# A change to a kernel

A Trainium2 kernel in raw Bass. Each change is traced through the code before it is run; then its result is given, and at the end why.

## The inputs

From the reference program:

~~~python
D_MODEL = 1024
BATCH = 1
SEQ = 1024
DEPTH = 1
MIX_WIDTH = D_MODEL
RWKV_WIDTH = MIX_WIDTH // 2
RWKV_HEAD_DIM = 64
RWKV_HEADS = RWKV_WIDTH // RWKV_HEAD_DIM
RWKV_DECAY_LORA = 64
RWKV_AAA_LORA = 64
RWKV_GATE_LORA = 128
RWKV_GN_EPS = 64e-5
GLA_WIDTH = MIX_WIDTH - RWKV_WIDTH
GLA_HEADS = 4
GLA_DV = GLA_WIDTH // GLA_HEADS
GLA_DK = GLA_DV // 2
GLA_KEY_WIDTH = GLA_HEADS * GLA_DK
GLA_GATE_LORA = 16
GLA_GATE_TEMP = 16.0
GLA_CHUNK = 64
CONV_WIDTH = 3
PLE_DIM = 256
D_FF = -(-8 * D_MODEL // (3 * 256)) * 256
NORM_EPS = 1e-6
RWKV_SPLITS = (RWKV_WIDTH, 2 * RWKV_WIDTH, 3 * RWKV_WIDTH,
               3 * RWKV_WIDTH + 2 * RWKV_DECAY_LORA,
               3 * RWKV_WIDTH + 2 * RWKV_DECAY_LORA + RWKV_AAA_LORA)
RWKV_IN_WIDTH = RWKV_SPLITS[-1] + RWKV_GATE_LORA
GLA_SPLITS = (2 * GLA_KEY_WIDTH + GLA_WIDTH, 2 * GLA_KEY_WIDTH + 2 * GLA_WIDTH)
GLA_IN_WIDTH = GLA_SPLITS[-1] + 2 * GLA_GATE_LORA
IN_WIDTH = RWKV_IN_WIDTH + GLA_IN_WIDTH
GRID_W = 64
def setup_inputs(seed=0):
    out = dict(first_inputs(seed))
    for name, value in second_inputs(seed + 1).items():
        if name != "x":
            out[name + "_2"] = value
    return out
def setup_inputs(seed=0):
    import zlib
    import numpy as np
    out = dict(_drawn_inputs(seed))
    spreads = {}
    factors = {'rwkv_ln_b': 5.857,
     'gla_a_up': 3.0,
     'ple_gate_b': 8.0,
     'ctx_2': 6.264,
     'c_ctx_2': 3.003,
     'b_ada_2': 3.407,
     'norm1_g_2': 8.0,
     'norm2_g_2': 22.074,
     'dw_bias_2': 36.919,
     'conv_ln_g_2': 51.803,
     'conv_ln_b_2': 47.371,
     'rpb_2': 25.1,
     'final_g_2': 21.769}
    for name, (base, spread) in spreads.items():
        noise = np.random.default_rng([zlib.crc32(name.encode()), seed]).standard_normal(out[name].shape)
        drawn = base * np.exp(spread * noise) if base else spread * noise
        out[name] = __import__('jax').numpy.asarray(drawn.astype(out[name].dtype))
    for name, factor in factors.items():
        out[name] = (out[name] * factor).astype(out[name].dtype)
    return out
~~~

## The kernel

This version passes the check below. Parts that the changes do not touch are left out, as marked.

~~~python
import math
from contextlib import ExitStack
import numpy as np
import concourse.bass as bass
from concourse import mybir
F32 = mybir.dt.float32
F32R = mybir.dt.float32r
ALU = mybir.AluOpType
ACTF = mybir.ActivationFunctionType
AX = mybir.AxisListType
PART = 128
TOK = 1024
HALF = 512
D = 1024
DC = D // PART
CH = 64
NBLK = TOK // PART
# ... lines 18 to 23 left out
GLEV = LEVELS
# ... lines 25 to 27 left out
CTX = 256
HEADS = 8
GRID = 64
ROWS = TOK // GRID
WIN_R, WIN_C = 8, 16
RPB_R, RPB_C = 2 * WIN_R - 1, 2 * WIN_C - 1
# ... lines 34 to 37 left out
def constants():
# ... lines 39 to 53 left out
        ps, pq = pos[:, None], pos[None, :]
# ... lines 55 to 87 left out
    tok = np.arange(TOK)
# ... lines 89 to 102 left out
        self.sem, self.step, self.n, self.at = nc.alloc_semaphore(name), step, 0, {}
    def one(self, *name):
        self.n += 1
        if name:
            self.at[name] = self.n
        return self.sem, self.step
# ... lines 109 to 121 left out
    def wait_ge(self, *marks):
        for counter, n in marks:
            if counter.real and n > self.seen.get(counter, 0):
                self.seen[counter] = n
                self.e.wait_ge(counter.sem, n * counter.step)
# ... lines 127 to 130 left out
def two(x):
    return x.rearrange("p (h t) -> p h t", h=2)
def half(h):
    return slice(h * HALF, (h + 1) * HALF)
def blk(n):
    return slice(n * PART, (n + 1) * PART)
def rep(ap, n):
    return ap.unsqueeze(1).to_broadcast([ap.shape[0], n] + list(ap.shape[1:]))
def rep_mid(ap, n):
    return ap.unsqueeze(2).to_broadcast([ap.shape[0], ap.shape[1], n, ap.shape[2]])
def rep_last(ap, n):
    return ap.to_broadcast([ap.shape[0], ap.shape[1], n])
H01 = [slice(0, 64), slice(64, 128)]
class Columns:
    def __init__(self):
        self.rows, self.at, self.n = [], {}, 0
    def add(self, name, ap2d):
        self.at[name] = self.n
# ... lines 149 to 154 left out
class Kernel:
# ... lines 156 to 164 left out
        self.t_misc, self.t_h, self.t_st, self.t_in = (self.transfer(n) for n in ("t_misc", "t_h", "t_st", "t_in"))
# ... lines 166 to 175 left out
        self.ps = nc.alloc_psum_tensor("ps", [PART, 8, HALF], F32)
# ... lines 177 to 205 left out
        at = self.cols_at[name] + k
        return self.cols[0:rows, at:at + 1]
    def bank2(self, j, m=PART, w=HALF):
        return self.ps[0:m, 2 * (j % 2):2 * (j % 2) + 2, 0:w]
# ... lines 210 to 245 left out
        self.ident, self.ones = sb("ident", [PART, PART]), sb("ones", [PART, PART])
# ... lines 247 to 254 left out
    def plan_block1(self):
# ... lines 256 to 305 left out
        self.rp = sb("b_rp", [HEADS * RPB_R, PART])
# ... lines 307 to 311 left out
        put = self.put
# ... lines 313 to 330 left out
        self.XT, self.S = ([sb(n, [PART, LANES, CH]) for k in range(2)] for n in ("s_XT", "s_S"))
# ... lines 332 to 347 left out
    def put(self, kb, name, shape, dt=F32):
        self.room = self.r0 + int(1024 * kb)
        return self.sb(name, shape, dt)
    def plan_tail(self):
        put, wide, rows = self.put, [PART, DC, TOK], [PART, NBLK, D]
        hf, row = [PART, DC, HALF], [PART, D]
        self.o_w, self.o_wh, self.ys = put(32, "o_w", [PART, DC, D]), put(140, "o_wh", [PART, DC, D], F32R), put(172, "ys_h", wide, F32R)
        self.o_wl, self.ys_l = put(32, "o_wl", [PART, DC, D], F32R), put(0, "ys_l", wide, F32R)
        self.H = put(64, "H", rows)
# ... lines 357 to 369 left out
        self.Yc, self.VVe, self.q, self.qr = put(32, "Yc", [PART, 4, TOK]), put(48, "VVe", [PART, NBLK, RW]), put(64, "q", [PART, 4, TOK]), put(80, "qr", [PART, 4, TOK])
        self.hc = [put(80, "hc_h", [PART, DC, CTX], F32R), put(88, "hc_l", [PART, DC, CTX], F32R)]
        self.cw = [[put(at + 4 * k, "cw", row, dt) for k in range(2)] for at, dt in ((96, F32), (112, F32R), (104, F32R))]
        self.kr, self.cp = put(152, "kr", [PART, 4, TOK]), put(168, "cp", [PART, 4, TOK + TAPS - 1])
        self.glu, self.vcT = put(184.5, "glu", [PART, TOK]), put(201, "vcT", [PART, CTX])
        self.vT = [self.glu, put(188.5, "vT", [PART, TOK])]
        self.kc, self.vc, self.crow, self.swap = put(192.5, "kc", [PART, 4, CTX]), put(196.5, "vc", [PART, 2, RW]), put(192.5, "crow", [PART, 2, D]), put(200.5, "swap", [PART, PART])
# ... lines 377 to 385 stand in the diff
        self.hx2 = [(put(48, "hx2_h0", hf, F32R), put(184, "hx2_l0", hf, F32R)), (put(0, "hx2_h1", hf, F32R), put(16, "hx2_l1", hf, F32R))]
        self.hs4_b = [put(96 + 4 * t, "hs4_b", row) for t in range(4)]
        self.f2 = self.mlp_tiles(1, uw=112, ul=112, uh=120, dw=128, dl=128, dh=136, hh=64, hl=72)
        self.relu, self.relu2, self.g2_row, self.fg = put(80, "relu", [PART, TOK]), put(84, "relu2", [PART, TOK]), put(32, "g2_row", row), put(36, "fg", row)
        self.o_row = [put(40 + 4 * k, "o_row", row) for k in range(2)]
    def mlp_tiles(self, nb, **at):
        t = {}
# ... lines 393 to 457 left out
    def pool_program(self):
# ... lines 459 to 461 left out
        self.meet(self.pool, "gla_in")
        self.gla_scan_pool()
        self.meet(self.pool, "gla_out")
        for q in range(32, 96):
            self.ada_pool(q)
        self.rwkv_zero_pool()
        self.meet(self.pool, "rwkv_in")
# ... lines 469 to 477 stand in the diff
        self.mlp2_pool()
    def split_load_sp(self, tag, ring, blocks, j, low=None):
        sp, w = self.sp, blocks[j]
        if j >= 2:
            sp.wait_ge((low or self.dve)[tag, "wl", j - 2])
        kc, m = w.shape[0] // PART, w.shape[1]
        sp.e.dma_start(ring[0][j % 2][:, 0:kc * m].rearrange("p (c n) -> p c n", c=kc), w.rearrange("(c p) n -> p c n", p=PART)) \
            .then_inc(*self.t_w[j % 2].one(tag, "w", j))
    def third_load_sp(self, tag, ring, blocks, j):
# ... lines 487 to 489 left out
        kc, m = w.shape[0] // PART, w.shape[1]
        sp.e.dma_start(ring[0][j % 3][:, 0:kc * m].rearrange("p (c n) -> p c n", c=kc), w.rearrange("(c p) n -> p c n", p=PART)) \
# ... lines 492 to 518 left out
    def split_pe(self, tag, ring, blocks, x, evac, order, ready={}, after={}, low=None):
        pe, ps, begun = self.pe, self.ps, set()
        for j, h in order:
            kc, m = blocks[j].shape[0] // PART, blocks[j].shape[1]
            wh, wl = (ring[n][j % len(ring[n])][:, 0:kc * m].rearrange("p (c n) -> p c n", c=kc) for n in (1, 2))
# ... lines 524 to 528 left out
            for k in range(kc):
# ... lines 530 to 532 left out
                mm = pe.e.matmul(ps[0:m, 2 * (j % 2) + h, :], wl[:, k, :], xh, start=False, stop=(k == kc - 1))
# ... lines 534 to 546 left out
    def rsqrt_dve(self, tag, n, sums, op0, c0, op1=None, c1=None, src=None, dst=None):
        dve = self.dve
        v, y, t = (self.st[:, k, 0:n] for k in range(3))
        dve.wait_ge(*sums)
        dve.c.tensor_scalar(v, self.ps[:, 4, 0:n] if src is None else src, c0, c1, op0, op1 if op1 is not None else ALU.bypass).then_inc(*dve.one(tag, "v"))
        dve.wait_ge(self.act[tag, "sqrt"])
        dve.c.reciprocal(y, y).then_inc(*dve.one())
# ... lines 554 to 556 left out
        dve.c.tensor_tensor(y if dst is None else dst, y, t, ALU.mult).then_inc(*dve.one(tag, "y"))
# ... lines 558 to 561 left out
    def over_dve(self, tag, cols, tmp):
# ... lines 563 to 565 left out
        dve.c.tensor_copy(wide, cols.unsqueeze(3).to_broadcast([PART, nb, heads, PART // heads])).then_inc(*dve.one(tag, "wide"))
# ... lines 567 to 577 left out
    def setup_sp(self):
        sp = self.sp
        sp.e.dma_start(self.ident[:], self.i["k_ident"]).then_inc(*self.t_misc.one("ident"))
        sp.wait_ge(self.dve["zeroed"])
        for at, k, src in self.columns.rows:
            sp.e.dma_start(self.rows[at % PART:at % PART + k, at // PART, 0:src.shape[1]], src).then_inc(*self.t_misc.one("rows"))
        self.meet(sp, "setup")
    def setup_pe(self):
        pe = self.pe
        pe.wait_ge(self.t_misc["rows"])
# ... lines 588 to 611 left out
    def load_x_act(self):
        act = self.act
        for t in range(NBLK):
# ... lines 615 to 617 left out
            act.e.activation(two(self.ps[:, 6:8, :].rearrange("p a b -> p (a b)")), two(self.x_row[t % 3][:]), ACTF.Square,
                             accum_out=self.st[:, 0, t:t + 1]).then_inc(*act.one("x_sq", t))
            act.wait_ge(self.dve["x_w", t])
            self.part_act(self.xs[0][:, :, blk(t)], self.x_w[t % 2][:], "x_h", t)
    def load_x_dve(self):
        dve, at = self.dve, self.cols_at["norm_mix_pre"]
# ... lines 624 to 626 left out
        for t in range(NBLK):
# ... lines 628 to 630 left out
            dve.e.tensor_tensor(self.x_w[t % 2][:], self.ps[:, 2 * (t % 2):2 * (t % 2) + 2, :].rearrange("p a (b t) -> p (a b) t", t=PART),
                                rep_last(self.cols[:, at:at + DC].unsqueeze(2), PART), ALU.mult).then_inc(*dve.one("x_w", t))
# ... lines 633 to 638 left out
    def gla_in_sp(self):
# ... lines 640 to 647 left out
        for d in range(2):
            sp.e.dma_start(self.g_aup[16 * d:16 * d + 16, 256 * d:256 * d + 256], i["gla_a_up"][0, d]).then_inc(*self.t_misc.one())
            sp.e.dma_start(self.g_ab[:, 256 * d:256 * d + 256], i["gla_a_b"][0, d:d + 1, :].to_broadcast([PART, 256])) \
                .then_inc(*self.t_misc.one("g_ab"))
# ... lines 652 to 658 left out
        sp.e.dma_start(self.dram["rpb"].rearrange("h r q c -> (h r) q c"), rep(self.rp[:], GRID)).then_inc(*self.t_h.one("rpb"))
# ... lines 660 to 662 left out
        sp.e.dma_start(self.dram["la"].rearrange("n p c -> p n c"), self.g_la[:]).then_inc(*self.t_misc.one("la"))
        self.meet(sp, "gla_in", self.t_misc["la"], self.t_h["rpb"])
    def gla_in_pe(self):
        pe, blocks = self.pe, self.gla_blocks()
        def decays(t):
            pe.wait_ge(self.dve["alo"], self.t_misc["g_ab"], self.act["x_inv"])
# ... lines 669 to 672 left out
        after = {(j, 1): (lambda t=j - 2: decays(t)) for j in range(2, 6)}
        after[0, 1] = lambda: self.over_pe("x", NBLK, self.x_w[0][:].rearrange("p a b -> p (a b)"))
# ... lines 675 to 680 left out
    def gla_in_act(self):
        act, at, blocks = self.act, self.cols_at, self.gla_blocks()
# ... lines 683 to 691 left out
        act.e.activation(two(self.g_inv[:]), self.ps[:, 6:8, :], ACTF.Copy).then_inc(*act.one("x_inv"))
        act.wait_ge(act["cc"])
        hs = (slice(0, NBLK // 2), slice(NBLK // 2, NBLK))
        for j in range(13):
# ... lines 696 to 704 left out
            if j == 4:
                act.c.activation(self.g_qkv[:, 0:2, :], self.g_qkv[:, 0:2, :], ACTF.Copy, scale=CH ** -0.5).then_inc(*act.one())
            if j == 7:
                for n, h in enumerate(hs):
                    act.wait_ge(self.dve["lb", n])
                    act.e.activation(self.g_lb[:, h], self.g_lb[:, h], ACTF.Exp).then_inc(*act.one("lb", n))
                for n, h in enumerate(hs):
                    act.c.activation(self.g_lb[:, h], self.g_lb[:, h], ACTF.Ln, bias=1.0).then_inc(*act.one("ln", n))
# ... lines 713 to 717 left out
    def gla_in_dve(self):
# ... lines 719 to 732 left out
        for j in range(13):
# ... lines 734 to 741 left out
            dve.c.tensor_tensor(two(to), self.bank2(j, rows), two(self.g_inv[0:rows]), ALU.mult).then_inc(*dve.one("g_read", j))
# ... lines 743 to 752 left out
            for t in (2 * j - 4, 2 * j - 3) if 2 <= j < 6 else ():
                dve.wait_ge(self.pe["g_la", t], self.t_misc["g_ab"])
# ... lines 755 to 767 left out
    def gla_scan_sp(self):
        sp, i, la = self.sp, self.i, self.dram["la"]
        sp.e.dma_start(self.g_eye[:], i["k_stack_eye"]).then_inc(*self.t_misc.one())
        sp.e.dma_start(self.gsum_raw[:], i["k_gsum"]).then_inc(*self.t_misc.one())
        sp.e.dma_start(self.gmask[:].rearrange("p a c -> p (a c)"), i["k_gla_mask"]).then_inc(*self.t_misc.one("gmask"))
# ... lines 773 to 785 left out
        at = self.gla_chunk(u)[d] * CH
# ... lines 787 to 791 left out
    def gla_sums_pe(self, g, pr):
        pe, t = self.pe, g // 2
        pe.wait_ge(self.pool["lal", t])
        for d in range(2):
# ... lines 796 to 801 left out
            pe.e.matmul(self.ps[:, d, :], self.g_lal[t % 2][rows, d, blk(pr)], self.gsum[rows, d, :], start=False, stop=True) \
                .then_inc(*pe.one("g_sum", g, pr, d))
    def gla_scan_pe(self):
        pe, act, dve, ps = self.pe, self.act, self.dve, self.ps
# ... lines 806 to 813 left out
        pe.wait_ge(act["gsum"], act["g_VT", 3], dve["g_VT", 7], self.t_misc["gmask"])
        for u in range(-2, NSUB):
# ... lines 816 to 822 left out
            if u >= 0:
                Qs, S, P, KeT, chunk = self.g_Qs[u % 2], self.g_S[u % 2], self.g_P[u % 2], self.g_KeT[u % 2], self.gla_chunk(u)
# ... lines 825 to 844 left out
        pe, ps, Kb, Qs = self.pe, self.ps, self.g_Kb[n % 2], self.g_Qs[n % 2]
# ... lines 846 to 868 left out
    def gla_scan_act(self):
        pe, act, dve, ps = self.pe, self.act, self.dve, self.ps
        L = [slice(0, 2), slice(2, 4)]
        self.gla_high_act(0)
        act.wait_ge(self.t_misc["gmask"])
        self.part_act(self.gsum[:].rearrange("p a c -> p (a c)"), self.gsum_raw[:], "gsum")
        for b in range(4):
            act.wait_ge(pe["g_VT", b])
            act.e.activation(self.g_VT[:, 2 * b:2 * b + 2].rearrange("p c l v -> p (c l v)"), ps[:, b, :], ACTF.Copy).then_inc(*act.one("g_VT", b))
        act.wait_ge(pe["g_VT", NBLK - 1])
        def exps(g, pr):
            for d in range(2):
                act.wait_ge(pe["g_sum", g, pr, d])
                if g >= 2:
                    act.wait_ge(dve["g_Qs", g - 2, d])
                    act.wait_ge(act["g_dec", g - 2])
                act.e.activation(self.g_E[g % 2][:, 2 * d + pr].rearrange("p a b -> p (a b)"), ps[:, d, :], ACTF.Exp).then_inc(*act.one("g_E", g, pr, d))
# ... lines 886 to 888 left out
        for u in range(-2, NSUB):
            n, g = u + 1, u + 2
            if 0 <= u < NSUB - 1:
                act.wait_ge(dve["g_S", u - 1])
                for l in range(4):
                    last = (CH - 1, 0)[l // 2]
                    act.e.activation(self.g_S[(u + 1) % 2][:, l, :], self.g_S[u % 2][:, l, :], ACTF.Copy,
                                     scale=self.g_E[u % 2][:, l, GLEV + 1, last:last + 1]).then_inc(*act.one("g_dec", u))
# ... lines 897 to 915 left out
    def gla_scan_dve(self):
        pe, act, dve, ps = self.pe, self.act, self.dve, self.ps
        L = [slice(0, 2), slice(2, 4)]
# ... lines 919 to 923 left out
        def scores(n, d):
            SM, P = self.g_SM[d], self.g_P[n % 2][:, L[d]]
            last = (CH - 1, 0)[d]
            dve.wait_ge(act["g_KeT", n, d])
            dve.c.tensor_tensor(SM[:], ps[:, 2 + 2 * d:4 + 2 * d, 0:GLEV * CH + 1], rep(self.gmask[:, d], 2), ALU.mult).then_inc(*dve.one("g_sm", n, d))
            a, b, c = (SM[:, :, k * 2 * CH:(k + 1) * 2 * CH] for k in range(3))
            dve.c.tensor_tensor(a, a, b, ALU.add).then_inc(*dve.one())
            dve.c.tensor_tensor(a, a, c, ALU.add).then_inc(*dve.one())
            dve.c.tensor_tensor(P, a[:, :, 0:CH], a[:, :, CH:2 * CH], ALU.add).then_inc(*dve.one())
            dve.c.tensor_tensor(P[:, :, last:last + 1], P[:, :, last:last + 1], SM[:, :, GLEV * CH:GLEV * CH + 1], ALU.add).then_inc(*dve.one("g_P", n, d))
        for u in range(-2, NSUB):
# ... lines 935 to 946 left out
            if 0 <= u < NSUB - 1:
                S = self.g_S[(u + 1) % 2][:].rearrange("p (d l) v -> p d (l v)", d=2)
# ... lines 949 to 1008 left out
        for dst, src in ((self.r_hsel[:], i["k_head_sel"]), (self.r_aup[:], i["rwkv_a_up"][0]), (self.eye[:], i["k_stack_eye"])):
# ... lines 1010 to 1044 left out
        pe, act, dve, ps = self.pe, self.act, self.dve, self.ps
# ... lines 1046 to 1073 left out
        blocks, after = self.rwkv_blocks(), {}
# ... lines 1075 to 1176 left out
    def rwkv_in_dve(self):
# ... lines 1178 to 1185 left out
        for j in range(15):
            dst, mu, rows = self.rwkv_dst(j)
# ... lines 1188 to 1260 left out
        for dst, src in ((self.r_hones[:], i["k_head_ones"]), (self.r_hsel2[:], i["k_head_sel"]), (self.r_gup[:], i["rwkv_g_up"][0]),
                         (self.r_sglo2[:], self.dram["lo"][2])):
# ... lines 1263 to 1265 left out
    def hb(self, d, b, at=0):
# ... lines 1267 to 1285 left out
    def right_sides_pe(self, u):
        pe, act, dve = self.pe, self.act, self.dve
        tok = [w[0] // CH for w in self.gla_where(u // 2, u % 2)]
        S, AR, MM = self.S[u % 2], self.AR[u % 3], self.MM[u % 3]
# ... lines 1290 to 1301 left out
    def rwkv_scan_pe(self):
        pe, act, dve, ps = self.pe, self.act, self.dve, self.ps
        for u in range(-2, NSUB):
            n, m = u + 2, u + 1
            sums = u % 2 == 0 and (u + 4) // 2 < NBLK
            if u >= 0:
                tok = [w[0] // CH for w in self.gla_where(u // 2, u % 2)]
                S, XT, AR, BKT, MM, NM = self.S[u % 2], self.XT[u % 2], self.AR[u % 3], self.BKT[u % 3], self.MM[u % 3], self.NM[u % 3]
# ... lines 1310 to 1383 left out
    def exps_act(self, t):
        act, pe, dve, ps = self.act, self.pe, self.dve, self.ps
        L = [slice(0, 4), slice(4, 8)]
# ... lines 1387 to 1394 left out
    def rwkv_scan_act(self):
        pe, act, dve, ps = self.pe, self.act, self.dve, self.ps
        L = [slice(0, 4), slice(4, 8)]
        for u in range(-2, NSUB):
# ... lines 1399 to 1405 left out
            if 0 <= u < NSUB // 2:
                for d in range(2):
                    tok = self.gla_where(u // 2, u % 2)[d][0]
# ... lines 1409 to 1433 left out
        dve.c.tensor_copy(self.Z16[:, :, 1], self.eye16[:]).then_inc(*dve.one("one", n))
# ... lines 1435 to 1453 left out
    def rwkv_scan_dve(self):
        pe, act, dve, ps = self.pe, self.act, self.dve, self.ps
        L = [slice(0, 4), slice(4, 8)]
# ... lines 1457 to 1461 left out
        def products(n, d):
            t, AR, F = n // 2, self.AR[n % 3], self.F[n % 3]
            tok, s = self.gla_where(t, n % 2)[d]
# ... lines 1465 to 1476 left out
            dve.c.tensor_copy(self.last[:, L[d]], self.Ei[:, L[d], last:last + 1]).then_inc(*dve.one("pr", n, d))
        for d in range(2):
            products(0, d)
        for u in range(-2, NSUB):
# ... lines 1481 to 1485 left out
                    dve.e.tensor_tensor(Sn[:, L[d]], S[:, L[d]], self.hb(d, 3), ALU.add).then_inc(*dve.one("S", u, d))
# ... lines 1487 to 1496 left out
            if u >= NSUB // 2:
                for d in range(2):
                    tok = self.gla_where(u // 2, u % 2)[d][0]
# ... lines 1500 to 1558 left out
    def rwkv_out_pe(self):
# ... lines 1560 to 1562 left out
        def sums(c):
# ... lines 1564 to 1666 left out
        pe, act, dve, ps = self.pe, self.act, self.dve, self.ps
# ... lines 1668 to 1726 left out
        act.e.activation(junk, x, ACTF.Square, accum_out=self.st[:, 0, c]).then_inc(*act.one(tag, "sq", t))
# ... lines 1728 to 1746 left out
    def turned(self, bank):
        return self.ps[:, bank:bank + 2, :].rearrange("p a (b t) -> p (a b) t", t=PART)
# ... lines 1749 to 1859 left out
        pe, act, dve, ps = self.pe, self.act, self.dve, self.ps
# ... lines 1861 to 1955 left out
    def mlp_dve(self, tag, f, nblk, finish, hidden, add, early, tail=lambda t: None):
# ... lines 1957 to 2014 left out
    def ple_sp(self):
        sp, i, pe = self.sp, self.i, self.pe
        sp.wait_ge(pe["f", "up", self.LAST, 1])
        sp.e.dma_start(self.p_row[:], i["p"].rearrange("a b (n p) c -> p (a b n) c", p=PART)).then_inc(*self.t_in.one("p"))
        sp.e.dma_start(self.pj[:], i["ple_proj"][0].rearrange("(c p) n -> p c n", p=PART)).then_inc(*self.t_misc.one("pj"))
# ... lines 2020 to 2033 left out
    def p_turn_pe(self):
        pe = self.pe
        pe.wait_ge(self.t_in["p"], self.dve["f", "hid", self.LAST])
# ... lines 2037 to 2081 left out
    def ple_act(self):
        act, pe, dve = self.act, self.pe, self.dve
        act.wait_ge(self.t_misc["pj"], dve["f", "hl", self.LAST])
# ... lines 2085 to 2095 left out
        for t in range(NBLK):
            act.wait_ge(pe["pp", t])
            act.e.activation(two(self.e[:, t, :]), self.bank2(t), ACTF.Copy).then_inc(*act.one("e", t))
        self.h2_high_act(0)
        self.h2_high_act(1)
        for t in range(NBLK + 1):
# ... lines 2102 to 2104 left out
            if t < NBLK:
                act.wait_ge(dve["gb", t])
                act.e.activation(self.bank2(t), self.bank2(t), ACTF.Sigmoid).then_inc(*act.one("sig", t))
# ... lines 2108 to 2131 left out
    def ple_dve(self):
# ... lines 2133 to 2152 left out
        for t in range(NBLK + 1):
# ... lines 2154 to 2158 left out
            if t < NBLK:
                dve.wait_ge(pe["gate", t])
                dve.c.tensor_tensor(self.bank2(t), self.bank2(t), two(self.b_row[:]), ALU.add).then_inc(*dve.one("gb", t))
# ... lines 2162 to 2166 left out
            if t < NBLK:
                dve.wait_ge(act["sig", t])
                dve.c.tensor_tensor(two(self.e[:, t, :]), self.bank2(t), two(self.e[:, t, :]), ALU.mult).then_inc(*dve.one("n4", "u", t))
# ... lines 2170 to 2180 left out
    def ada_act(self, q):
        act, g, k = self.act, q // DC, q % DC
        act.wait_ge(self.t_a[q % 4]["aw", q])
        for who in self.ada_whos(q):
# ... lines 2185 to 2189 left out
            act.e.activation(to[:], self.aw[q % 4][:], ACTF.Copy, scale=self.cc[:, k, who:who + 1]).then_inc(*act.one("ada", q, who))
# ... lines 2191 to 2211 left out
    def ada_bias_dve(self, g):
        dve, b_ada = self.dve, self.cols_at["b_ada_2"] + 4 * g
        dve.wait_ge(self.pe["ada", g])
        for who in range(2 if g < 4 else 1):
            sums = self.ps[:, 4 + g % 2, 8 * who:8 * who + 8].rearrange("p (b two) -> p b two", two=2)[:, :, 0]
            dve.e.tensor_tensor(self.mod[:, 4 * g:4 * g + 4, who], sums, self.cols[:, b_ada:b_ada + 4], ALU.add).then_inc(*dve.one("ada", g))
    def ada_gain_dve(self):
        dve, at = self.dve, self.cols_at
        for k, (g, sc, who) in enumerate((("norm1_g_2", 8, 0), ("norm1_g_2", 8, 1), ("norm2_g_2", 32, 0))):
# ... lines 2221 to 2226 left out
    def mixers2_sp(self):
        sp, i, pe, act, dve = self.sp, self.i, self.pe, self.act, self.dve
        blocks = self.in2_blocks()
        sp.e.dma_start(self.crow[:], i["ctx_2"].rearrange("a (n p) c -> p (a n) c", p=PART)).then_inc(*self.t_in.one("ctx"))
        sp.e.dma_start(self.swap[:], i["k_swap"]).then_inc(*self.t_misc.one("swap"))
        for j in range(2, 20):
            self.split_load_sp("u", self.cw, blocks, j, self.pool if j == 2 else self.dve)
            if j == 15:
                sp.wait_ge(pe["VV", 3])
                sp.e.dma_start(self.rope[0][:], i["k_rope_cos"]).then_inc(*self.t_misc.one())
                sp.e.dma_start(self.rope[1][:], i["k_rope_sin"]).then_inc(*self.t_misc.one("rope"))
        sp.wait_ge(dve["ln_sum"])
        sp.e.dma_start(self.cmask[:], i["k_col_mask"]).then_inc(*self.t_misc.one())
        sp.e.dma_start(self.aeye[:], i["k_stack_eye"]).then_inc(*self.t_misc.one("a_const"))
        for h in range(HEADS):
# ... lines 2242 to 2244 left out
            sp.e.dma_start(self.bias[H:H + 64, h // 2, :, :], src).then_inc(*self.t_st.one("bias"))
        sp.wait_ge(pe["u", 19])
        sp.e.dma_start(self.VVo[0:64], self.VVe[64:128, 0:NBLK - 1, :]).then_inc(*self.t_in.one())
        sp.e.dma_start(self.VVo[64:128], self.VVe[0:64, 1:NBLK, :]).then_inc(*self.t_in.one("VV"))
# ... lines 2249 to 2267 left out
    def values_turn_pe(self, n):
        pe = self.pe
        pe.wait_ge(self.act["vT", n])
        if n:
            pe.wait_ge(self.act["VV", n - 1])
# ... lines 2273 to 2276 left out
        tr.then_inc(*pe.one("VV", n))
    def swap_pe(self, c, src, base, *ready):
        pe = self.pe
        pe.wait_ge(self.t_misc["swap"], *ready)
# ... lines 2281 to 2283 left out
    def norm_mean_pe(self):
        pe = self.pe
        pe.wait_ge(self.dve["ln_sum"], self.act["kvc", 15], self.act["VV", 3])
        for h in range(2):
            mm = pe.e.matmul(self.ps[:, 4 + h, :], self.ones[:], self.qr[:, 0, half(h)], start=True, stop=True)
        mm.then_inc(*pe.one("ln_mean"))
    def norm_sums_pe(self):
        pe = self.pe
        pe.wait_ge(self.dve["ln_sq", 3])
        for t in range(NBLK):
            mm = pe.e.matmul(self.ps[:, 4, 2 * t:2 * t + 2], self.qr[:, 1, blk(t)], self.ones[:, 0:2], start=True, stop=True)
        mm.then_inc(*pe.one("ln", "sums"))
    def norm_over_pe(self):
        pe = self.pe
        pe.wait_ge(self.dve["ln", "wide"])
        for t in range(NBLK):
            tr = pe.e.transpose(self.ps[:, 4 + t // 4, (t % 4) * PART:(t % 4 + 1) * PART], self.qr[:, 2, blk(t)], self.ident[:])
        tr.then_inc(*pe.one("ln", "over"))
    def mixers2_pe(self):
        pe, ps, act, dve = self.pe, self.ps, self.act, self.dve
# ... lines 2304 to 2306 left out
        after = {(j, 0): (lambda j=j: self.context_product_pe(j)) for j in range(8, 16)}
        after[0, 0] = lambda: self.hx_turn_pe(NBLK - 2)
        after[1, 0] = lambda: self.hx_turn_pe(NBLK - 1)
        after[1, 1] = self.context_pe
        for n in range(4):
            after[9 + n, 1] = lambda n=n: self.values_turn_pe(n)
        after[13, 1] = lambda: self.swap_pe(4, self.kr[:, 0, :], 6, act["u", 12], act["VV", 3])
        after[15, 1] = lambda: self.swap_pe(5, self.kr[:, 1, :], 6, act["u", 13], dve["rope", 4])
# ... lines 2315 to 2319 left out
        both(16, (self.norm_mean_pe,), (self.swap_pe, 6, self.kr[:, 2, :], 6, act["u", 14], dve["rope", 5]))
        both(17, (self.norm_sums_pe,), (self.swap_pe, 7, self.kr[:, 3, :], 6, act["u", 15], dve["rope", 6]))
# ... lines 2322 to 2328 left out
    def mixers2_act(self):
# ... lines 2330 to 2334 left out
        act.wait_ge(self.t_in["ctx"])
        for n in range(2):
            self.square_act("n6", n, 56, self.crow[:, n, :], self.glu[:])
        for j in range(20):
# ... lines 2339 to 2344 left out
            if j < 8:
                if j % 2 == 0:
                    if j:
                        act.wait_ge(dve["u", j - 1])
                    act.e.activation(two(self.glu[:]), self.bank2(j), ACTF.Sigmoid).then_inc(*act.one("u", j))
            elif j < 12:
                n = j - 8
                if n == 0:
                    act.wait_ge(dve["u", 7])
                act.e.activation(two(self.vT[n % 2][:]), self.bank2(j), ACTF.Copy).then_inc(*act.one("u", j))
                if n:
                    act.wait_ge(pe["VV", n - 1])
                act.e.activation(self.vcT[:], self.ps[:, 4, 0:CTX], ACTF.Copy).then_inc(*act.one("kvc", j))
                act.at["vT", n] = act.n
# ... lines 2359 to 2365 stand in the diff
                    self.values_out_act(3)
                elif j == 16:
                    self.norm_squares_act()
                elif j == 17:
                    self.rsqrt_act("ln", 2 * NBLK)
                elif j == 18:
                    self.norm_out_act()
        self.meet(act, "mixers2")
    def norm_squares_act(self):
        act, dve = self.act, self.dve
        inv, tmp = self.qr[:, 1, :], self.qr[:, 2:4, :]
# ... lines 2377 to 2381 left out
    def norm_out_act(self):
        act, dve = self.act, self.dve
        for c in range(4):
            act.wait_ge(dve["conv", c])
            act.e.activation(self.Yc[:, c, :], self.Yc[:, c, :], ACTF.Silu, scale=self.col("conv_ln_g_2", c), bias=self.col("conv_ln_b_2", c)) \
                .then_inc(*act.one("conv", c))
    def values_out_act(self, n):
# ... lines 2389 to 2391 left out
        act.wait_ge(self.pe["VV", n])
        act.e.activation(self.VVe[:, :, blk(n)], self.turned(6), ACTF.Copy).then_inc(*act.one())
        act.e.activation(self.vc[:, :, blk(n)], self.ps[:, 5, 0:CTX].rearrange("p (a c) -> p a c", a=2), ACTF.Copy).then_inc(*act.one("VV", n))
    def mixers2_dve(self):
        act, pe, dve, ps = self.act, self.pe, self.dve, self.ps
# ... lines 2397 to 2406 left out
        def context():
            dve.wait_ge(pe["c_t"])
            turned = ps[:, 4:8, :].rearrange("p b (c t) -> p (b c) t", c=2)
            dve.c.tensor_tensor(turned, turned, rep_last(self.gain[:, 1, :].unsqueeze(2), CTX), ALU.mult).then_inc(*dve.one())
            dve.c.tensor_tensor(turned, turned, rep_last(self.mod[:, 0:DC, 1:2], CTX), ALU.add).then_inc(*dve.one("c_m"))
# ... lines 2412 to 2422 left out
        def rope(c, base):
            src, dst = (self.q[:, c, :], self.qr[:, c, :]) if c < 4 else (self.kr[:, c - 4, :], self.kr[:, c - 4, :])
            dve.wait_ge(pe["rope", c], self.t_misc["rope"])
            dve.e.tensor_tensor(ps[:, base:base + 2, :], ps[:, base:base + 2, :], two(self.rope[1][:]), ALU.mult).then_inc(*dve.one())
            dve.e.tensor_tensor(dst, src, self.rope[0][:], ALU.mult).then_inc(*dve.one())
            dve.c.tensor_tensor(two(dst), two(dst), ps[:, base:base + 2, :], ALU.add).then_inc(*dve.one("rope", c))
        mean, inv, tmp = self.qr[:, 0, :], self.qr[:, 1, :], self.qr[:, 2:4, :]
# ... lines 2430 to 2444 left out
        def norm_inverse():
            self.rsqrt_dve("ln", 2 * NBLK, [pe["ln", "sums"]], ALU.mult, 1.0 / RW, ALU.add, 1e-6, src=ps[:, 4, 0:2 * NBLK])
# ... lines 2447 to 2453 left out
        for s in range(20):
# ... lines 2455 to 2457 left out
            if s < 8 and s % 2:
                g = s // 2
                dve.wait_ge(act["u", s - 1])
                dve.e.tensor_tensor(two(self.cp[:, g, pad:pad + TOK]), two(self.glu[:]), self.bank2(1), ALU.mult).then_inc(*dve.one("u", s))
# ... lines 2462 to 2467 left out
            elif s == 15:
                norm_sum()
                rope(5, 6)
            elif s == 16:
                norm_centre()
                rope(6, 6)
            elif s == 17:
                norm_inverse()
                rope(7, 6)
            elif s == 18:
                norm_scale()
                rope(1, 6)
        for c, base in ((0, 4), (3, 6), (2, 4)):
            rope(c, base)
# ... lines 2482 to 2487 stand in the diff
        for r in (2 * t, 2 * t + 1):
            rs = min(max(r - WIN_R // 2, 0), ROWS - WIN_R)
            out.append((rs, WIN_R - 1 + rs - r))
        return out
    def attention_sp(self):
        sp = self.sp
# ... lines 2494 to 2647 stand in the diff
        self.row_sp(self.g1_row, self.dram["rows"][1:2, :], self.t_b[0], "g1_row")
        self.row_sp(self.g7, self.dram["rows"][2:3, :], self.t_b[1], "g7")
        for t in range(NBLK):
            sp.e.dma_start(self.H2[:, t, :], self.dram["h"][t]).then_inc(*self.t_r[t].one("h3", t))
    def mix2_pe(self):
        pe, act, dve, pool = self.pe, self.act, self.dve, self.pool
        for t in range(NBLK):
# ... lines 2655 to 2672 left out
    def hx2_high_act(self, t):
        self.act.wait_ge(self.dve["n7", "sh", t])
        self.part_act(self.hx2[t // 4][0][:, :, blk(t % 4)], self.turned(self.hn_bank(t)), "n7", "h", t)
    def hx2_low_dve(self, t):
        dve, bank = self.dve, self.hn_bank(t)
# ... lines 2678 to 2680 left out
        self.part_dve(self.hx2[t // 4][1][:, :, blk(t % 4)], self.turned(bank), self.hx2[t // 4][0][:, :, blk(t % 4)], "n7", "l", t)
    def y2_high_act(self, t):
        act = self.act
        act.e.activation(self.y2_h[:, 0:4, blk(t)], self.Ya[:, :, blk(t)], ACTF.Copy).then_inc(*act.one())
        act.e.activation(self.y2_h[:, 4:8, blk(t)], self.Yc[:, :, blk(t)], ACTF.Copy).then_inc(*act.one("y2_h", t))
    def y2_low_dve(self, t):
        dve = self.dve
        dve.wait_ge(self.act["y2_h", t])
        self.low_in_place(dve, self.Ya_l[:, :, blk(t)], self.Ya[:, :, blk(t)], self.y2_h[:, 0:4, blk(t)])
# ... lines 2690 to 2711 left out
    def mix2_dve(self):
# ... lines 2713 to 2719 left out
        for t in range(NBLK):
# ... lines 2721 to 2725 left out
            dve.c.tensor_tensor(self.bank2(t), self.bank2(t), two(self.g1_row[:]), ALU.mult).then_inc(*dve.one())
            dve.wait_ge(self.t_r[t]["h3", t])
            dve.c.tensor_tensor(two(self.H2[:, t, :]), two(self.H2[:, t, :]), self.bank2(t), ALU.add).then_inc(*dve.one("n7", "h", t))
# ... lines 2729 to 2759 left out
    def mlp2_act(self):
        act, dve = self.act, self.dve
        def relu(g):
# ... lines 2763 to 2765 left out
            act.e.activation(two(self.relu[:]), self.bank2(g), ACTF.Relu).then_inc(*act.one("m", "relu", g))
# ... lines 2767 to 2818 left out
~~~

## The check

Each version is built for the chip and then run in the instruction-level simulator with its race detector on. The run must end, and the outputs must be finite and agree with the reference within bounds. A version can fail by a data race, a semaphore race, a deadlock, NaN or inf, wrong values, a read of memory that it has not written, or a refusal by the build. The simulator fills memory that was never written with NaN and refuses most reads of bytes that still belong to an earlier tile.

## Change 1, to the kernel above

~~~diff
--- before.py
+++ after.py
@@ -377,9 +377,10 @@
         self.rope = put(184.5, "cos", [PART, TOK]), put(188.5, "sin", [PART, TOK])
         self.VVo, self.bias, self.Ya = put(14, "VVo", [PART, NBLK - 1, RW]), put(168, "bias", [PART, 4, RPB_R, GRID]), put(96, "Ya", [PART, 4, TOK])
         self.cmask, self.aeye = put(183, "cmask", [PART, GRID]), put(183.25, "aeye", [PART, CH])
-        self.mx, self.sm = put(183.5, "mx", [PART, 8]), put(183.75, "sm", [PART, 8])
-        self.Qb, self.Qc, self.ob = put(144, "Qb", [PART, 8, PART]), put(148, "Qc", [PART, 8, PART]), put(28, "ob", [PART, 8, PART])
-        self.sc, self.P, self.PT = ([put(at + 3 * k, n, [PART, 768]) for k in range(2)] for n, at in (("sc", 0), ("P", 6), ("PT", 184)))
+        a_st = put(183.5, "a_st", [PART, 2, 4, 8])
+        self.a_st = [[a_st[:, x, k, :] for k in range(4)] for x in range(2)]
+        self.P, self.sc = ([[put(at + w * (2 * x + n), name, [PART, 256 * w]) for n in range(2)] for x in range(2)] for name, at, w in (("P", 0, 3), ("sc", 144, 2)))
+        self.PT, self.ob = [put(184 + 3 * n, "PT", [PART, 768]) for n in range(2)], [put(28 + 2 * k, "ob", [PART, 8, CH]) for k in range(2)]
         self.o2_w, self.o2_h, self.y2_h, self.H2 = put(112, "o2_w", [PART, DC, D]), put(0, "o2_h", [PART, DC, D], F32R), put(64, "y2_h", wide, F32R), put(152, "H2", rows)
         self.o2_l, self.Ya_l, self.Yc_l = put(112, "o2_l", [PART, DC, D], F32R), put(96, "Ya_l", [PART, 4, TOK], F32R), put(32, "Yc_l", [PART, 4, TOK], F32R)
         self.g1_row, self.hs_b, self.g7 = put(144, "g1_row", row), put(148, "hs_b", row), put(200, "g7", row)
@@ -469,9 +470,6 @@
         self.rwkv_scan_pool()
         self.rwkv_out_pool()
         self.ple_pool()
-        self.pool.wait_ge(self.pe["u", 19])
-        for x in (self.Qb, self.Qc, self.ob):
-            self.pool.e.memset(x[:], 0.0).then_inc(*self.pool.one("ob0"))
         self.meet(self.pool, "mixers2")
         self.meet(self.pool, "attention")
         self.mix2_pool()
@@ -2359,7 +2357,7 @@
                 self.values_out_act(n - 1)
             else:
                 dst = self.q[:, j - 16, :] if j >= 16 else self.kr[:, j - 12, :]
-                act.e.activation(two(dst), self.bank2(j), ACTF.Copy).then_inc(*act.one("u", j))
+                act.e.activation(two(dst), self.bank2(j), ACTF.Copy, scale=self.SC if j >= 16 else 1.0).then_inc(*act.one("u", j))
                 if j < 16:
                     act.e.activation(self.kc[:, j - 12, :], self.ps[:, 4, 0:CTX], ACTF.Copy).then_inc(*act.one("kvc", j))
                 if j == 12:
@@ -2482,6 +2480,7 @@
         self.meet(dve, "mixers2")
     SC = 64 ** -0.5
     K8 = WIN_R * GRID
+    PAIRS = NBLK * 4
     @staticmethod
     def windows(t):
         out = []
@@ -2494,154 +2493,140 @@
         self.meet(sp, "attention")
     def attention_pe(self):
         pe, act, dve, ps = self.pe, self.act, self.dve, self.ps
-        pe.wait_ge(self.t_misc["a_const"], self.pool["ob0"])
-        def scores(t, u):
-            b, key = 2 * (u % 2), self.windows(t)[u // 4][0] * GRID
-            pe.wait_ge(dve["Qb", t, u // 4], act["Qc", t, u // 4])
-            if u >= 2:
-                pe.wait_ge(act["sc", t, u - 2], dve["sc", t, u - 2])
-            elif t:
-                pe.wait_ge(act["sc", t - 1, u + 6], dve["sc", t - 1, u + 6])
-            pe.e.matmul(ps[:, b, :], self.Qb[:, u, :], self.kr[:, u % 4, key:key + self.K8], start=True, stop=True)
-            pe.e.matmul(ps[:, b + 1, 0:CTX], self.Qc[:, u, :], self.kc[:, u % 4, :], start=True, stop=True).then_inc(*pe.one("sc", t, u))
-        def turn_probs(t, u):
-            pe.wait_ge(act["exp", t, u])
-            if u:
-                pe.wait_ge(act["PT", t, u - 1], dve["PT", t, u - 1])
-            elif t:
-                pe.wait_ge(act["PT", t - 1, 7], dve["PT", t - 1, 7])
-            for j in range(6):
-                tr = pe.e.transpose(ps[:, 4 + j // 4, (j % 4) * PART:(j % 4 + 1) * PART], self.P[u % 2][:, blk(j)], self.ident[:])
-            tr.then_inc(*pe.one("PT", t, u))
-        def values(t, u):
-            pr, rs = u % 4, self.windows(t)[u // 4][0]
-            pe.wait_ge(act["PT", t, u], dve["PT", t, u])
-            if t == 0 and u == 0:
-                pe.wait_ge(self.t_in["VV"])
-            if u == 4:
-                pe.wait_ge(dve["ob", t, 0])
-            elif u == 0 and t:
-                pe.wait_ge(dve["ob", t - 1, 1])
+        def scores(g):
+            t, pr = divmod(g, 4)
+            for n in range(2):
+                tok, key = (2 * t + n) * GRID, self.windows(t)[n][0] * GRID
+                if g:
+                    pe.wait_ge(dve["sc", g - 1, n])
+                for H in H01:
+                    mm = pe.e.matmul(ps[H, n, :], self.qr[H, pr, tok:tok + GRID], self.kr[H, pr, key:key + self.K8], start=True, stop=True)
+            for n in range(2):
+                tok = (2 * t + n) * GRID
+                if g >= 2:
+                    pe.wait_ge(act["exp", g - 2, n])
+                for H in H01:
+                    mm = pe.e.matmul(ps[H, 2 + g % 2, n * CTX:(n + 1) * CTX], self.q[H, pr, tok:tok + GRID], self.kc[H, pr, :], start=True, stop=True)
+            mm.then_inc(*pe.one("sc", g))
+        def turn_probs(g, n):
+            pe.wait_ge(act["exp", g, n])
+            if g:
+                pe.wait_ge(act["PT", g - 1, n], dve["PT", g - 1])
+            for j in range(6 * n, 6 * n + 6):
+                tr = pe.e.transpose(ps[:, 4 + j // 4, (j % 4) * PART:(j % 4 + 1) * PART], self.P[g % 2][n][:, blk(j % 6)], self.ident[:])
+            tr.then_inc(*pe.one("PT", g, n))
+        def values(g, n):
+            t, pr = divmod(g, 4)
+            rs, at = self.windows(t)[n][0], (2 * pr + n) * CH
+            pe.wait_ge(act["PT", g, n], dve["PT", g])
             for j in range(6):
                 v = (self.VVo, self.VVe)[rs % 2 == 0][:, rs // 2 + j, blk(pr)] if j < 4 else self.vc[:, j - 4, blk(pr)]
-                mm = pe.e.matmul(ps[:, 6, blk(pr)], self.PT[u % 2][:, blk(j)], v, start=(j == 0), stop=(j == 5))
-            mm.then_inc(*pe.one("val", t, u))
-        def fold(t, n):
-            pe.wait_ge(dve["ob", t, n])
-            if t:
-                pe.wait_ge(act["Y", t - 1, n])
-            for u in range(4):
-                mm = pe.e.matmul(ps[:, 7, (4 * n + u) * GRID:(4 * n + u + 1) * GRID], self.ob[:, 4 * n + u, :], self.aeye[:], start=True, stop=True)
-            mm.then_inc(*pe.one("fold", t, n))
-        for t in range(NBLK):
-            scores(t, 0)
-            scores(t, 1)
+                for H in H01:
+                    mm = pe.e.matmul(ps[H, 7, at:at + CH], self.PT[n][:, blk(j)][:, H], v[:, H], start=(j == 0), stop=(j == 5))
+            mm.then_inc(*pe.one("val", g, n))
+        def fold(t):
+            pe.wait_ge(dve["ob", t])
             for u in range(8):
-                if u < 6:
-                    scores(t, u + 2)
-                if u:
-                    values(t, u - 1)
-                turn_probs(t, u)
-                if u == 5:
-                    fold(t, 0)
-            values(t, 7)
-            fold(t, 1)
+                for H in H01:
+                    mm = pe.e.matmul(ps[H, 7, u * GRID:(u + 1) * GRID], self.ob[t % 2][H, u, :], self.aeye[H], start=True, stop=True)
+            mm.then_inc(*pe.one("fold", t))
+        pe.wait_ge(self.t_misc["a_const"])
+        scores(0)
+        scores(1)
+        for g in range(self.PAIRS):
+            t, pr = divmod(g, 4)
+            turn_probs(g, 0)
+            turn_probs(g, 1)
+            if pr == 0 and t:
+                fold(t - 1)
+            if g + 2 < self.PAIRS:
+                scores(g + 2)
+            if g == 0:
+                pe.wait_ge(self.t_in["VV"])
+            if pr == 0 and t:
+                pe.wait_ge(act["Y", t - 1])
+            values(g, 0)
+            values(g, 1)
+        fold(NBLK - 1)
         self.meet(pe, "attention")
     def attention_act(self):
         pe, act, dve, ps = self.pe, self.act, self.dve, self.ps
-        act.wait_ge(self.pool["ob0"])
-        def scale(t, u):
-            x = u % 2
-            act.wait_ge(pe["sc", t, u])
-            if t or u >= 2:
-                act.wait_ge(act["exp", t, u - 2] if u >= 2 else act["exp", t - 1, u + 6])
-            act.e.activation(self.sc[x][:, self.K8:], ps[:, 2 * x + 1, 0:CTX], ACTF.Copy, scale=self.SC).then_inc(*act.one("sc", t, u))
-        def exps(t, u):
-            x = u % 2
-            act.wait_ge(dve["high", t, u])
-            if t or u >= 2:
-                act.wait_ge(pe["PT", t, u - 2] if u >= 2 else pe["PT", t - 1, u + 6])
-            if t and u % 4 == 0:
-                act.wait_ge(dve["ob", t - 1, u // 4])
-            act.c.activation(self.P[x][:], self.sc[x][:], ACTF.Exp, bias=self.mx[:, u:u + 1], accum_out=self.sm[:, u:u + 1]) \
-                .then_inc(*act.one("exp", t, u))
-        def turned(t, u):
-            act.wait_ge(pe["PT", t, u])
-            if t or u >= 2:
-                act.wait_ge(pe["val", t, u - 2] if u >= 2 else pe["val", t - 1, u + 6])
-            act.e.activation(self.PT[u % 2][:, 0:512], ps[:, 4, :], ACTF.Copy).then_inc(*act.one("PT", t, u))
-        def folded(t, n):
-            act.wait_ge(pe["fold", t, n])
-            tok = (2 * t + n) * GRID
-            act.e.activation(self.Ya[:, :, tok:tok + GRID], ps[:, 7, 256 * n:256 * n + 256].rearrange("p (u c) -> p u c", u=4), ACTF.Copy) \
-                .then_inc(*act.one("Y", t, n))
-        for t in range(NBLK):
+        def exps(g, n):
+            u, (nctx, high, s_win, s_ctx) = 2 * (g % 4) + n, self.a_st[g // 4 % 2]
+            act.wait_ge(dve["sc", g, n])
+            if g >= 2:
+                act.wait_ge(pe["PT", g - 2, n])
+            if g >= 8:
+                act.wait_ge(dve["ob", g // 4 - 2])
+            P = self.P[g % 2][n]
+            act.e.activation(P[:, 0:self.K8], self.sc[g % 2][n][:], ACTF.Exp, scale=-1.0, bias=high[:, u:u + 1], accum_out=s_win[:, u:u + 1]).then_inc(*act.one())
+            act.e.activation(P[:, self.K8:], ps[:, 2 + g % 2, n * CTX:(n + 1) * CTX], ACTF.Exp, bias=high[:, u:u + 1], accum_out=s_ctx[:, u:u + 1]) \
+                .then_inc(*act.one("exp", g, n))
+        def turned(g, n):
+            act.wait_ge(pe["PT", g, n])
+            if g:
+                act.wait_ge(pe["val", g - 1, n])
+            act.e.activation(self.PT[n][:, CTX * n:CTX * n + HALF], ps[:, 4 + 2 * n, :], ACTF.Copy).then_inc(*act.one("PT", g, n))
+        def folded(t):
+            act.wait_ge(pe["fold", t])
             for n in range(2):
                 tok = (2 * t + n) * GRID
-                if t:
-                    act.wait_ge(pe["sc", t - 1, 4 * n + 3])
-                for H in H01:
-                    act.e.activation(self.Qc[H, 4 * n:4 * n + 4, H], self.q[H, :, tok:tok + GRID], ACTF.Copy).then_inc(*act.one("Qc", t, n))
-            scale(t, 0)
-            exps(t, 0)
-            for u in range(8):
-                if u < 7:
-                    scale(t, u + 1)
-                turned(t, u)
-                if u < 7:
-                    exps(t, u + 1)
-                if u == 5:
-                    folded(t, 0)
-            folded(t, 1)
+                act.e.activation(self.Ya[:, :, tok:tok + GRID], ps[:, 7, :].rearrange("p (u n c) -> p n u c", u=4, n=2)[:, n], ACTF.Copy).then_inc(*act.one("Y", t))
+        exps(0, 0)
+        exps(0, 1)
+        for g in range(self.PAIRS):
+            turned(g, 0)
+            turned(g, 1)
+            if g % 4 == 0 and g:
+                folded(g // 4 - 1)
+            if g + 1 < self.PAIRS:
+                exps(g + 1, 0)
+                exps(g + 1, 1)
+        folded(NBLK - 1)
         self.meet(act, "attention")
     def attention_dve(self):
         pe, act, dve, ps = self.pe, self.act, self.dve, self.ps
-        dve.wait_ge(self.t_misc["a_const"], self.pool["ob0"])
-        def softmax(t, u):
-            x, off = u % 2, self.windows(t)[u // 4][1]
-            if t == 0 and u < 4:
-                dve.e.tensor_tensor(self.bias[:, u], self.bias[:, u], rep(self.cmask[:], RPB_R), ALU.add).then_inc(*dve.one("bias"))
-                dve.c
-            dve.wait_ge(pe["sc", t, u])
-            if t or u >= 2:
-                dve.wait_ge(act["exp", t, u - 2] if u >= 2 else act["exp", t - 1, u + 6])
-            dve.e.scalar_tensor_tensor(out=self.sc[x][:, 0:self.K8].rearrange("p (r c) -> p r c", c=GRID),
-                                       in0=ps[:, 2 * x, :].rearrange("p (r c) -> p r c", c=GRID), scalar=self.SC,
-                                       in1=self.bias[:, u % 4, off:off + WIN_R, :], op0=ALU.mult, op1=ALU.add).then_inc(*dve.one("sc", t, u))
-            dve.wait_ge(act["sc", t, u])
-            dve.c.tensor_reduce(self.mx[:, u:u + 1], self.sc[x][:], AX.X, ALU.max, negate=True).then_inc(*dve.one("high", t, u))
-        def turned(t, u):
-            dve.wait_ge(pe["PT", t, u])
-            if t or u >= 2:
-                dve.wait_ge(pe["val", t, u - 2] if u >= 2 else pe["val", t - 1, u + 6])
-            dve.e.tensor_copy(self.PT[u % 2][:, 512:], ps[:, 5, 0:256]).then_inc(*dve.one("PT", t, u))
-        def normalise(t, n):
-            sums = self.sm[:, 4 * n:4 * n + 4]
-            dve.wait_ge(act["exp", t, 4 * n + 3])
-            dve.e.reciprocal(sums, sums).then_inc(*dve.one())
-            dve.wait_ge(pe["val", t, 4 * n + 3])
-            if t:
-                dve.wait_ge(pe["fold", t - 1, n])
+        dve.wait_ge(self.t_misc["a_const"])
+        def softmax(g):
+            t, pr = divmod(g, 4)
+            nctx, high, s_win, s_ctx = self.a_st[t % 2]
+            if t == 0:
+                dve.e.tensor_tensor(self.bias[:, pr], self.bias[:, pr], rep(self.cmask[:], RPB_R), ALU.add).then_inc(*dve.one("bias"))
+            dve.wait_ge(pe["sc", g])
+            dve.e.tensor_reduce(nctx[:, 2 * pr:2 * pr + 2], ps[:, 2 + g % 2, :].rearrange("p (n c) -> p n c", n=2), AX.X, ALU.max, negate=True) \
+                .then_inc(*dve.one("ctx", g))
             dve.c
-            o6 = ps[:, 6, :].rearrange("p (u c) -> p u c", u=4)
-            for H in H01:
-                dve.e.tensor_tensor(self.ob[H, 4 * n:4 * n + 4, H], o6[H, :, H], rep_last(sums[H].unsqueeze(2), CH), ALU.mult) \
-                    .then_inc(*dve.one("ob", t, n))
-        for t in range(NBLK):
             for n in range(2):
-                tok = (2 * t + n) * GRID
-                if t:
-                    dve.wait_ge(pe["sc", t - 1, 4 * n + 3])
-                for H in H01:
-                    dve.e.tensor_copy(self.Qb[H, 4 * n:4 * n + 4, H], self.qr[H, :, tok:tok + GRID]).then_inc(*dve.one("Qb", t, n))
-            softmax(t, 0)
-            for u in range(8):
-                if u < 7:
-                    softmax(t, u + 1)
-                if u == 4:
-                    normalise(t, 0)
-                turned(t, u)
-            normalise(t, 1)
+                u, off = 2 * pr + n, self.windows(t)[n][1]
+                if g >= 2:
+                    dve.wait_ge(act["exp", g - 2, n])
+                dve.e.tensor_tensor_reduce(out=self.sc[g % 2][n][:], in0=ps[:, n, :], in1=self.bias[:, pr, off:off + WIN_R, :].rearrange("p r c -> p (r c)"),
+                                           scale=-1.0, scalar=nctx[:, u:u + 1], op0=ALU.add, op1=ALU.min, accum_out=high[:, u:u + 1]).then_inc(*dve.one("sc", g, n))
+        def turned(g):
+            for n in range(2):
+                dve.wait_ge(pe["PT", g, n])
+                if g:
+                    dve.wait_ge(pe["val", g - 1, n])
+                dve.e.tensor_copy(self.PT[n][:, HALF * (1 - n):HALF * (1 - n) + CTX], ps[:, 5, CTX * n:CTX * (n + 1)]).then_inc(*dve.one("PT", g))
+        def normalise(t):
+            nctx, high, s_win, s_ctx = self.a_st[t % 2]
+            dve.wait_ge(act["exp", 4 * t + 3, 1])
+            dve.e.tensor_tensor(s_win, s_win, s_ctx, ALU.add).then_inc(*dve.one())
+            dve.c.reciprocal(s_win, s_win).then_inc(*dve.one())
+            dve.wait_ge(pe["val", 4 * t + 3, 1])
+            if t >= 2:
+                dve.wait_ge(pe["fold", t - 2])
+            dve.c.tensor_tensor(self.ob[t % 2][:], ps[:, 7, :].rearrange("p (u c) -> p u c", u=8), rep_last(s_win.unsqueeze(2), CH), ALU.mult) \
+                .then_inc(*dve.one("ob", t))
+        softmax(0)
+        softmax(1)
+        for g in range(self.PAIRS):
+            if g % 4 == 0 and g:
+                normalise(g // 4 - 1)
+            turned(g)
+            if g + 2 < self.PAIRS:
+                softmax(g + 2)
+        normalise(NBLK - 1)
         self.meet(dve, "attention")
     def mix2_sp(self):
         sp, i = self.sp, self.i
~~~

### Trace

1. Hunks in order.
- Plan: `a_st` at 183.5, `P` at 0 (four of 3 KiB), `sc` at 144 (four of 2 KiB), `PT` at 184 and 187, `ob` at 28 and 30. `Qb`, `Qc`, `mx` and `sm` go.
- Pool: the `ob0` memsets go.
- `mixers2_act`: copies for j>=16 gain `scale=self.SC`.
- `PAIRS` = 32.
- Attention on PE, ACT and DVE is rewritten over g = 4t+pr with n = 0, 1. Window scores use banks 0 and 1, context banks 2 and 3, transposes banks 4 to 6, values and fold bank 7.

2. Space and layout. `P` ends at 12 KiB, before `VVo` at 14. `ob` is 8·64·4 = 2 KiB, so it spans 28 to 32, and `Yc` starts at 32. `sc` ends at 152, where `kr` starts. `a_st` is 2·4·8·4 = 256 bytes, 183.5 to 183.75. `PT` ends at 190, before `kc` at 192.5. Nothing live overlaps.

3. Removed memsets. Does anything read a byte they used to zero? `Qb` and `Qc` are gone. `ob[t % 2][:]` is written whole, [128, 8, 64], before `fold` reads it. `P` is written at 0:512 and 512:768, and `PT` in two parts covering 768. The `ob0` waits have no printed user left. `scores` now reads `qr` and `kr` directly, whereas formerly PE waited on `dve["Qb", ...]`. The order now rests on `self.meet(..., "mixers2")`, called by the engines. Its body is left out, but its use looks like a barrier.

4. Arithmetic. `q` carries 1/8, and `rope` is linear, so `qr` carries it too. `nctx` is minus the context maximum. `tensor_tensor_reduce` with `scale=-1.0` gives sc = -(s+bias), and with `op1=ALU.min` from `nctx`, high = -max over both parts. `Exp` with scale -1 and bias `high` is exp(s+bias-max). The context part uses the same bias. The sums are added, inverted, and multiplied per u. This is the same softmax. The DVE instruction has one PSUM tensor input, `ps[:, n, :]`, which the Trainium skill's PSUM page allows.

5. Value indices. For n=0, blocks j=0..3 land in bank 4 and j=4,5 in bank 5 columns 0:256. ACT copies bank 4 to `PT[0][:, 0:512]`, and DVE copies bank 5 columns 0:256 to 512:768. For n=1, j=6,7 land in bank 5 columns 256:512 and j=8..11 in bank 6. DVE fills `PT[1][:, 0:256]`, and ACT fills 256:768. The fold outputs dims on partitions H at column u·64 with u = 2pr+n, and `folded` picks n with `"p (u n c) -> p n u c"`. This is right.

6. Accumulation in bank 7. In `values`, j=0 has start set for both H; the two H halves lie in different quadrants, and each column group finishes before the next one starts. A later start clears bits only, so finished data stays. This holds.

7. Deadlock walk. PE issues `scores(0)`, then `scores(1)`, which waits for `dve["sc", 0, n]`; DVE's `softmax(0)` needs only `pe["sc", 0]`. At g=0 PE waits for exp(0,0), which ACT issues first. `scores(2)` needs sc(1), done before DVE's loop, and exp(0). At g=4: PE `fold(0)` waits for ob(0); DVE's `normalise(0)` waits for val(3,1), issued in PE's g=3 trip. PE then waits for Y(0); ACT's g=4 trip does `turned(4,·)` and then `folded(0)`. At the end, `fold(7)` follows `normalise(7)`, and `folded(7)` follows it. No cycle.

8. Reuse waits. `sc[g % 2][n]` waits for exp(g-2,n), `P` for PT(g-2,n), `PT[n]` for val(g-1,n), `s_win` for ob(g//4-2), and `ob` for fold(t-2). `high` is rewritten two t later, behind exp(g-2). All addresses are covered.

9. Banks, which are a separate question from addresses.
- Banks 0 and 1: only PE and DVE; PE waits for sc(g-1,n).
- Banks 2 and 3: both n share one bank. PE writes columns 0:256 after `act["exp", g - 2, 0]`; could ACT still be reading columns 256:512 for exp(g-2,1)? PE's `turn_probs(g-2, 1)` comes earlier in its queue and waits for `act["exp", g-2, 1]`. Closed. DVE's reduce precedes ACT's read through `dve["sc", g, n]`.
- Bank 7: `fold` waits for ob, and values wait for Y. Closed.

10. Bank 5. PE issues `turn_probs(g, 0)` and directly `turn_probs(g, 1)`. The second writes bank 5 columns 256:512 with j=6,7. Its waits are `act["exp", g, 1]`, `act["PT", g - 1, 1]` and `dve["PT", g - 1]`. DVE, once `pe["PT", g, 0]` arrives, reads `ps[:, 5, 0:256]` with `tensor_copy`. Does any wait of `turn_probs(g, 1)` follow that read? exp(g,1) depends on `dve["sc", g, 1]`, from `softmax(g)`, which stands before `turned(g)` in DVE's order; on PT(g-2,1); and on ob(g//4-2). All precede the read. For g=0 the only wait is exp(0,1). In the other direction, the DVE n=0 read waits only for PT(g,0), not for PT(g,1). So a PE write and a DVE read of one bank, in all four quadrants, are unordered in every trip.

11. Does this count? The columns are disjoint, but the Trainium skill's PSUM page states that TensorE writing and VectorE reading the same bank and quadrant at once collide even at disjoint columns, and asks for guarding by bank. The overlap is practical: when exp(g,1) is already done as PE reaches `turn_probs(g, 1)`, its first transposes run exactly while DVE copies the n=0 columns 0:256 of bank 5. The removed code had `turn_probs(t, u)` wait for both readers of banks 4 and 5 before rewriting either, and values in bank 6 waited for `ob`.

12. Weighing. Arithmetic, space, waits on addresses and progress hold as printed. The one defect is bank 5, shared by the two halves of a transpose step with nothing between the DVE read of the first and the PE write of the second. It exists from g=0 on. The remaining doubt is whether the detector flags a bank shared at disjoint columns; the check's own wording includes bank conflicts. The forecast is a data race on PSUM bank 5.

Verdict before the run: it fails with a data race (chance of passing: 33 in 100).

### Result

The version failed with a data race.

~~~text
PsumBankConflict: PSUM bank conflict (core 0): DVE READ(ps) and the earlier PE WRITE(ps) both use PSUM bank 5, partitions 0-31, and nothing orders them: the earlier instruction is PE instruction #13353 and engine DVE is only synchronized with PE instructions through #13351.
Prior Instruction I-15554 :  PE Matmult out=[dt.float32@ps_set+2944:[[4096, 128], [1, 128]]] in=[dt.float32@ident_2_50_set:[[128, 128], [1, 128]], dt.float32@P_245_293_set+128:[[768, 128], [1, 128]]] start_tensor_calc=True stop_tensor_calc=True is_transpose=True tile_size=(128, 128) tile_position=(0, 0) 
Current Instruction I-28689 : DVE TensorCopy wait:S[pe]>=913 out=[dt.float32@PT_252_300_set+512:[[768, 128], [1, 256]]] in=[dt.float32@ps_set+2560:[[4096, 128], [1, 256]]]  update:S[dve]++1
~~~

## Trying a fix

Step 10 found this fault. The PE write at `ps_set+2944` is bank 5, column 384, so j=7 of `turn_probs(g, 1)`; the DVE read at `ps_set+2560`, into `PT` at 512, is the n=0 `tensor_copy`. DVE must await both transpose groups.

~~~diff
--- before.py
+++ after.py
@@ -2605,5 +2605,5 @@
         def turned(g):
             for n in range(2):
-                dve.wait_ge(pe["PT", g, n])
+                dve.wait_ge(pe["PT", g, 1])
                 if g:
                     dve.wait_ge(pe["val", g - 1, n])
~~~

Both DVE copies now follow j=7, and the next `turn_probs` waits for `dve["PT", g - 1]`, so bank 5 is ordered both ways. No cycle arises: `turn_probs(g, 1)` needs only exp(g,1) and the copies of g-1, all reachable before `turned(g)`. Banks 4 and 6 have ACT as their only reader, behind its own waits. The remaining risk is a second fault hidden behind this one, in the arithmetic or in left-out lines such as `meet`; it looks modest. Chance of passing: 84 in 100.

The patched version passed the check.

The run confirms that the wait on the second mark is enough for the check, which found nothing hidden behind this conflict; the patched version was not run on a chip. The patch cures the fault. It gives up the overlap of the n=0 DVE copy with `turn_probs(g, 1)`. The split ACT copies, the new scores and the two-part softmax of the change stay. The fix was said to be one that DVE must make, which is too strong: by the printed code `turn_probs(g, 1)` could instead wait for a mark of its own set by the n=0 DVE copy of trip g. That variant was not run.

## Why change 1 failed

The rule that decides the case comes from the Trainium skill's PSUM page and from the message: a bank and quadrant must be guarded as a whole, even at disjoint columns. In the passing kernel all six transposes preceded both copies out of banks 4 and 5, and the next call waited for both readers.

On a chip the fault can show whenever the two accesses overlap: the page measured the collision as a hardware error, with mostly wrong data in the read. The failing version was not run on one.

The trace in hindsight. The forecast was right, by the true cause. Step 10 decided it, and it holds: it followed both directions on bank 5 and listed the waits of `turn_probs(g, 1)`, none of which depends on the n=0 copy of the same trip. Step 12 says that the check's own wording includes bank conflicts, but the printed check lists a data race and never mentions PSUM banks. The result settles the doubt that step 12 leaves open: the checker does flag a shared bank at disjoint columns. Step 3 rested on the unseen body of `meet`, and step 4 on an assumed meaning of `scale`, `op1` and `scalar` in `tensor_tensor_reduce`. The patched version keeps both and passes, so the check accepts them. It also keeps the loop order of step 7 and ends. The runs showed no second fault.

To carry over. When a PSUM staging step is split in two so that a reader may start after the first part, check each bank that both parts write: a wait on the first part's mark does not order the reader against the second part's writes to that bank, even in other columns.
